# A change to a kernel

A Trainium2 kernel in raw Bass. Each change is traced through the code before it is run; then its result is given, and at the end why.

## The inputs

From the reference program:

~~~python
D_MODEL = 1024
BATCH = 1
SEQ = 512
DEPTH = 1
PLE_DIM = 256
SB_HEADS = 8
SB_HEAD_DIM = 64
SB_BLOCK = 128
RET_HEADS = 8
RET_QK_DIM = 64
RET_V_DIM = 128
RET_CHUNK = 128
ROPE_BASE = 10000.0
D_FF = 2816
CONV_WIDTH = 3
EPS = 1e-6
SB_W = SB_HEADS * SB_HEAD_DIM
RET_QK_W = RET_HEADS * RET_QK_DIM
RET_V_W = RET_HEADS * RET_V_DIM
IN_SPLITS = (SB_W, SB_W, SB_W, RET_QK_W, RET_QK_W, RET_V_W, RET_V_W, D_MODEL, D_MODEL)
D_IN = SB_W * 3 + RET_QK_W * 2 + RET_V_W * 2 + D_MODEL * 2
kernel_name = "hybrid_stickbreak_retention_convglu_ple"
_drawn_inputs = setup_inputs
def setup_inputs(seed: int = 0) -> dict:
    key = jax.random.key(seed)
    ks = jax.random.split(key, 20)
    def nrm(k, shape, fan_in):
        return jax.random.normal(k, shape, jnp.float32) * (fan_in ** -0.5)
    def gain(k, shape):
        return 1.0 + 0.1 * jax.random.normal(k, shape, jnp.float32)
    L = DEPTH
    return {
        "x": jax.random.normal(ks[0], (BATCH, SEQ, D_MODEL), jnp.float32),
        "p": jax.random.normal(ks[1], (DEPTH, BATCH, SEQ, PLE_DIM), jnp.float32),
        "g_mix": gain(ks[2], (L, D_MODEL)),
        "w_in": nrm(ks[3], (L, D_MODEL, D_IN), D_MODEL),
        "sb_q_gain": gain(ks[4], (L, SB_HEADS, SB_HEAD_DIM)),
        "sb_k_gain": gain(ks[5], (L, SB_HEADS, SB_HEAD_DIM)),
        "ret_norm_gain": gain(ks[6], (L, RET_HEADS, RET_V_DIM)),
        "w_branch_sb": nrm(ks[7], (L, SB_W, D_MODEL), SB_W),
        "w_branch_ret": nrm(ks[8], (L, RET_V_W, D_MODEL), RET_V_W),
        "w_out": nrm(ks[9], (L, D_MODEL, D_MODEL), D_MODEL),
        "g_ffn": gain(ks[10], (L, D_MODEL)),
        "w_up": nrm(ks[11], (L, D_MODEL, 2 * D_FF), D_MODEL),
        "conv_w": nrm(ks[12], (L, CONV_WIDTH, D_FF), CONV_WIDTH),
        "conv_b": 0.02 * jax.random.normal(ks[13], (L, D_FF), jnp.float32),
        "w_down": nrm(ks[14], (L, D_FF, D_MODEL), D_FF),
        "g_ple": gain(ks[15], (L, D_MODEL)),
        "w_ple_gate": nrm(ks[16], (L, D_MODEL, D_MODEL), D_MODEL),
        "w_ple_proj": nrm(ks[17], (L, PLE_DIM, D_MODEL), PLE_DIM),
    }
def setup_inputs(seed=0):
    import zlib
    import numpy as np
    out = dict(_drawn_inputs(seed))
    spreads = {}
    factors = {'sb_q_gain': 3.773, 'sb_k_gain': 3.613, 'conv_b': 6.035, 'g_ple': 3.797}
    for name, (base, spread) in spreads.items():
        noise = np.random.default_rng([zlib.crc32(name.encode()), seed]).standard_normal(out[name].shape)
        drawn = base * np.exp(spread * noise) if base else spread * noise
        out[name] = __import__('jax').numpy.asarray(drawn.astype(out[name].dtype))
    for name, factor in factors.items():
        out[name] = (out[name] * factor).astype(out[name].dtype)
    return out
~~~

## The kernel

This version passes the check below. Parts that the changes do not touch are left out, as marked.

~~~python
from contextlib import ExitStack
import concourse.bass as bass
from concourse import mybir
F32 = mybir.dt.float32
F32R = mybir.dt.float32r
I32 = mybir.dt.int32
ALU = mybir.AluOpType
ACT = mybir.ActivationFunctionType
P = 128
SEQ = 512
D = 1024
KD = D // P
NT = SEQ // P
PAIRS = 4
FB = 2816 // P
# ... lines 16 to 26 left out
UP0 = OUT0 + KD
DOWN0 = UP0 + 2 * FB
# ... lines 29 to 32 left out
GATE_PAIRS = 5
UP_BLOCKS = (5, 7, 9, 11, 13, 15, 17)
DOWN_I = GATE_PAIRS + len(UP_BLOCKS)
PLE0 = DOWN0 + 3 * KD
PLET0 = DOWN0 + KD
# ... lines 38 to 50 left out
A_X = 0
# ... lines 52 to 56 left out
A_RS, A_ACC, A_CONV, A_C, A_SQR, A_U = 8, 9, 10, 12, 13, 16
# ... lines 58 to 60 left out
HALF = SEQ // 2
T_FORM = {1: 30, 2: 28, 4: 26}
A_SD = (10, 11, 12, 16)
A_SU = (13, 14, 15, 9)
A_USNAP = 17
# ... lines 66 to 71 stand in the diff
C_ONES, C_BLOCK, C_IDENT, C_NEGU, C_NEG1, C_MASK = range(6)
N_CONST = 6
G_MIX, G_FFN, G_PLE, G_RET, G_SBQ, G_SBK = 0, 8, 16, 24, 32, 36
N_GAIN = 40
def build(nc, xT, pT, w_in, w_a, w_b, w_out, w_up, w_down, w_pg, w_pp, g_mix, g_ffn, g_ple, g_ret, g_sbq, g_sbk,
          conv_w, conv_b, consts, decay, rope, outT):
    with ExitStack() as ctx:
        def sb(name, shape, dt):
            return ctx.enter_context(nc.sbuf_tensor(name, shape, dt))
        def sem(name):
            return ctx.enter_context(nc.semaphore(name))
        hi = sb("hi", [P, N_TILES, SEQ], F32R)
        lo = sb("lo", [P, N_TILES, SEQ], F32R)
        fs = sb("fs", [P, N_F32, SEQ], F32)
# ... lines 86 to 93 left out
        mrev = sb("mrev", [P, SEQ], F32)
# ... lines 95 to 97 left out
        cw = sb("cw", [P, 4, FB, 1], F32)
        eps = sb("eps", [P, 1], F32)
        eps_sq = sb("eps_sq", [P, 1], F32)
        bank = [ctx.enter_context(nc.psum_tensor(f"dense{b}", [P, SEQ], F32)) for b in range(3)]
        z = ctx.enter_context(nc.psum_tensor("z", [P, 2, SEQ], F32))
        aty = ctx.enter_context(nc.psum_tensor("aty", [P, 3, SEQ], F32))
        misc, ybank = aty[:, 0, :], aty[:, 2, :]
        bank += [aty[:, 1, :], aty[:, 2, :]]
        s_wdma = [sem(f"s_wdma{r}") for r in range(RING)]
        s_whi, s_wlo, s_used = sem("s_whi"), sem("s_wlo"), sem("s_used")
# ... lines 108 to 133 left out
        s_read = sem("s_read")
# ... lines 135 to 139 left out
        s_gsum, s_gthi, s_gtlo, s_dx = sem("s_gsum"), sem("s_gthi"), sem("s_gtlo"), sem("s_dx")
        s_prod, s_snap, s_comb = sem("s_prod"), sem("s_snap"), sem("s_comb")
        s_xt, s_rsq, s_rehi, s_relo, s_acc = sem("s_xt"), sem("s_rsq"), sem("s_rehi"), sem("s_relo"), sem("s_acc")
        s_rst, s_rln, s_rrs = sem("s_rst"), sem("s_rln"), sem("s_rrs")
        s_achi, s_aclo = sem("s_achi"), sem("s_aclo")
        s_w1hi, s_w1lo = sem("s_w1hi"), sem("s_w1lo")
# ... lines 146 to 152 stand in the diff
            return (A_T, A_T + 2, A_G, A_T + 2)[p]
        def first_square(t):
            return fs[:, (A_RS, A_FAC)[t], :]
# ... lines 156 to 159 left out
        def ple_gate_row(m):
            return fs[:, A_U + (1 if m == KD - 1 else 0), :]
        def width(i):
            return SEQ - P * i
        def read(tile):
            return tile - (OUT0 - 17)
# ... lines 166 to 177 left out
        def group_width(g):
            return (SEQ, SEQ, 2 * P)[g]
# ... lines 180 to 218 left out
        def quarter(t, row, col):
            return t[:, 4 * row:4 * row + 4, col * HALF:(col + 1) * HALF]
        def h_quarter(t, row, col):
            return quarter(t, row, col).rearrange("p (t u) n -> p t u n", u=2)
# ... lines 223 to 228 left out
        def weight_form(n, i):
            return fs[:, (A_S if i < GATE_PAIRS else A_SU if i < DOWN_I else A_SD)[n - 1], :].rearrange("p (k n) -> p k n", k=4)
        def g_part(t, row, col, part):
            k0 = T_G + 4 * row + 2 * part
            return t[:, k0:k0 + 2, col * HALF:(col + 1) * HALF]
        def up_next(n):
            return UP_BLOCKS[n + 1] - 1 if n + 1 < len(UP_BLOCKS) else FB - 4
        def up_copy(half):
            return fs[:, A_USNAP, half * HALF:(half + 1) * HALF]
        def two_halves(row):
            return fs[:, row, :].rearrange("p (u n) -> p u n", u=2)
        def down_k(c):
            return DOWN_K[DOWN_ORDER[c - DOWN0][1]]
        def down_banks(p):
# ... lines 243 to 248 stand in the diff
            return fs[:, A_SNAP, HALF:SEQ]
        def region(n):
            return (z[:, 0, 0:HALF], z[:, 1, 0:HALF], aty[:, 0, 0:HALF], aty[:, 1, 0:HALF])[n - 1]
        def gate_half(m, t, half):
            return fs[:, A_SG[m % 3] + t, half * HALF:(half + 1) * HALF]
# ... lines 254 to 257 left out
        def half_bank(m, half):
            return (z if m == KD - 2 else aty)[:, (0 if m == KD - 2 else 1) + half, 0:SEQ // 2]
        block = ctx.enter_context(nc.Block())
        @block.sync
        def _(sp):
# ... lines 263 to 266 left out
            def load_x(i):
                sp.dma_start(fs[:, A_X + 2 * i:A_X + 2 * i + 2, :], xT[:, 2 * i:2 * i + 2, :]).then_inc(s_x[i], 16)
# ... lines 269 to 294 left out
            def double(tile, done):
                for hd in range(2):
                    sp.dma_start(by_head(hd)[other(hd), tile, :].bitcast(F32), by_head(hd)[own(hd), tile, :].bitcast(F32)).then_inc(done, 16)
# ... lines 298 to 360 left out
            def store(m):
                sp.wait_ge(s_y, m + 1)
                sp.dma_start(outT[m], fs[:, A_X + m, :]).then_inc(s_out, 16)
# ... lines 364 to 376 left out
            sp.dma_start(outT[KD - 2], fs[:, A_X + KD - 2, :]).then_inc(s_out, 16)
            for half in range(2):
                cols = slice(half * SEQ // 2, (half + 1) * SEQ // 2)
                sp.wait_ge(s_y, KD + 1 + half)
                sp.dma_start(outT[KD - 1][:, cols], fs[:, A_X + KD - 1, cols]).then_inc(s_out, 16)
            sp.wait_ge(s_out, 16 * (KD + 1))
        @block.gpsimd
        def _(pool):
# ... lines 385 to 392 left out
            for n in H_ORDER[H_DVE:]:
# ... lines 394 to 396 left out
                nc.gpsimd.tensor_tensor(x, x, fs[:, A_RS, :], ALU.mult).then_inc(s_hf, 1)
        @block.tensor
        def _(pe):
# ... lines 400 to 404 left out
            def chunk(c, r, b, kt, tile0, hooks=None, k_first=0, last=True, before=None, halved=False, used=1):
# ... lines 406 to 410 left out
                for k in range(kt):
# ... lines 412 to 415 left out
                    if k == kt - 1:
                        ins.then_inc(s_used, used)
                    if hooks and k in hooks:
                        hooks[k]()
            def stat(w, src, done):
                return mm(misc, cst[:, w, :], fs[:, src, :], start=True, stop=True).then_inc(done, 1)
# ... lines 422 to 521 left out
            def r_values(j, g):
# ... lines 523 to 528 left out
                for i in r_group(g):
                    cols, row = slice(i * P, (i + 1) * P), slice(at, at + width(i))
# ... lines 531 to 536 left out
            def r_v(j, hooks, before):
                c = SLOTS * j + 7
                pe.wait_ge(s_wlo, c + 2)
                for step in range(2 * KD):
                    k, half = step // 2, step % 2
# ... lines 542 to 549 left out
                    if step == 2 * KD - 1:
                        ins.then_inc(s_used, 2)
# ... lines 552 to 628 left out
            def product(out, r, k0, moving, start):
# ... lines 630 to 632 left out
                ins.then_inc(s_prod, 1)
# ... lines 634 to 640 left out
            pe.wait_ge(s_read, 1)
            chunk(MERGE0 + 1, 1, 1, KD, T_H)
            pe.wait_ge(s_read, 2)
# ... lines 644 to 646 left out
            for m in range(2, KD - 1):
# ... lines 648 to 670 left out
                pe.wait_ge(s_read, 2 * m - 1)
                branch_a(c + 2, r3, 1, used=3)
                pe.wait_ge(s_read, 2 * m)
# ... lines 674 to 676 left out
            pe.wait_ge(s_read, 13)
            branch_b(OUT0 - 1, 1, 1)
            def tile(t, b, c, r, kt, tile0, **kw):
                pe.wait_ge(s_read, read(t) - 3)
# ... lines 681 to 698 left out
            def up_block(n):
# ... lines 700 to 707 left out
                product(region(1), r1, 4, moving_h(1, 0), False)
                pe.wait_ge(s_form, 5 * i + 3)
                product(region(3), r3, 0, moving_uform(2), True)
                pe.wait_ge(s_form, 5 * i + 4)
                pe.wait_ge(s_usnap, 2 * n + 2)
                product(region(2), r1, 0, moving_h(1, 1), False)
                pe.wait_ge(s_wlo, c + 2)
                product(region(4), r2, 4, moving_uform(4), True)
                pe.wait_ge(s_form, 5 * i + 5)
                pe.wait_ge(s_ucomb, 6 * n + 1)
                product(region(3), r2, 0, moving_uform(3), False)
            for f in range(1, UP_BLOCKS[-1] + 1):
                if f in UP_BLOCKS:
                    up_block(UP_BLOCKS.index(f))
                else:
                    up(2 * f, (UP0 + 2 * f) % 3, used=3 if f - 1 in UP_BLOCKS else 1)
                    up(2 * f + 1, (UP0 + 2 * f + 1) % 3)
            up(2 * UP_BLOCKS[-1] + 2, (UP0 + 2 * UP_BLOCKS[-1] + 2) % 3, used=3)
            for u in range(2 * UP_BLOCKS[-1] + 3, 2 * FB):
                up(u, (UP0 + u) % 3)
            def moving_g(row, col):
                return lambda t, k: t[:, T_G + 4 * row + k, col * HALF:(col + 1) * HALF]
            def moving_gform(n):
                if n == 3:
                    return moving_g(0, 1)
                return lambda t, k: t[:, T_GFORM[n] + k // 2, (k % 2) * HALF:(k % 2 + 1) * HALF]
            def down_plain(c, b, **kw):
                t = DOWN_ORDER[c - DOWN0][1]
                chunk(c, c % RING, b, DOWN_K[t], T_G + sum(DOWN_K[:t]), k_first=(0 if t == 1 else DOWN_K[1]),
                      last=(t == 2), **kw)
            def down_products(p):
                i, c = DOWN_I + p, down_first(p)
                r1, r2, r3 = c % RING, (c + 1) % RING, (c + 2) % RING
# ... lines 741 to 747 stand in the diff
                pe.wait_ge(s_gtlo, 4)
# ... lines 749 to 755 stand in the diff
                pe.wait_ge(s_wlo, c + 2)
# ... lines 757 to 763 stand in the diff
                pe.wait_ge(s_read, read(DOWN0) - 3 if p < 2 else read(DOWN0 + 2 * p - 4))
                down_plain(c, top, used=3 if p else 1)
                pe.wait_ge(s_read, read(DOWN0 + 1) - 3 if p < 2 else read(DOWN0 + 2 * p - 3))
                down_plain(c + 1, bottom)
                down_plain(c + 2, top, before=None if p else {4: (s_glo, FB - 1), 5: (s_glo, FB)})
# ... lines 769 to 777 left out
            def ple_tile(at, q, kt, tile0, **kw):
                tile(PLET0 + at, (PLET0 + q) % 3, PLE0 + at, q % 3, kt, tile0, **kw)
# ... lines 780 to 784 left out
            def half_tile(m, half):
                at = ple_place(m)[1]
                cols = slice(half * SEQ // 2, (half + 1) * SEQ // 2)
                pe.wait_ge(s_wlo, PLE0 + at + 1)
                for k in range(PB):
                    ins = split3(half_bank(m, half), w_hi[at % 3][:, k, :], w_lo[at % 3][:, k, :],
# ... lines 791 to 798 left out
        def _(act):
            def run(out, src, func, done, **kw):
                return nc.scalar.activation(out, src, func, **kw).then_inc(done, 1)
# ... lines 802 to 806 left out
            def high(third, r, kt=8, first=False):
                act.wait_ge(s_wdma[r], 16 * (third + 1))
                if not first:
                    act.wait_ge(s_used, 3 * third + r - 2)
                nc.scalar.copy(w_hi[r][:, 0:kt, :], w_f[r][:, 0:kt, :]).then_inc(s_whi, 1)
# ... lines 812 to 816 left out
            def first_square_of(t):
                act.wait_ge(s_used, t + 1)
# ... lines 819 to 828 left out
            nc.scalar.copy(w_hi[1][:, 0:4, :], w_f[1][:, 0:4, :]).then_inc(s_w1hi, 1)
            nc.scalar.copy(w_hi[1][:, 4:8, :], w_f[1][:, 4:8, :]).then_inc(s_whi, 1)
# ... lines 831 to 836 left out
            def evac(j, s):
                act.wait_ge(s_used, SLOTS * j + s + 1)
# ... lines 839 to 846 left out
                nc.scalar.copy(dst, bank[s % 3][:, :]).then_inc(s_evac, 1)
# ... lines 848 to 888 left out
            def zero_half(tile):
                act.wait_ge(s_used, RAW_X)
# ... lines 891 to 897 left out
            def high_rv(j, half):
                act.wait_ge(s_used, SLOTS * j + 9)
                nc.scalar.copy(rv_rows(hi, half), rv_bank(half)).then_inc(s_vhi, 1)
            def high_y(j):
                act.wait_ge(s_yf, j + 1)
                nc.scalar.copy(hi[:, bass.ds(T_YR + 2 * j, 2), :], fs[:, A_Y:A_Y + 2, :]).then_inc(s_yrhi, 1)
            def r_high(j, g):
# ... lines 905 to 909 left out
                nc.scalar.copy(r_pair(hi, g), z[:, :, 0:r_width(g)]).then_inc(s_rahi, 1)
            def y_raw(j):
                act.wait_ge(s_vr, 3 * j + 3)
                nc.scalar.copy(fs[:, A_Y:A_Y + 2, :], aty[:, 1:3, :]).then_inc(s_yraw, 1)
# ... lines 914 to 916 left out
            def y_square_high(j):
                act.wait_ge(s_ysq, j + 1)
                nc.scalar.copy(yq(hi), norm_y_pair()).then_inc(s_yqhi, 1)
# ... lines 920 to 926 left out
            def y_out(j, hd):
# ... lines 928 to 930 left out
                nc.scalar.copy(fs[:, A_YE + hd, :], ybank).then_inc(s_ysraw, 1)
# ... lines 932 to 935 left out
            def y_high(j):
                act.wait_ge(s_ysadd, 2 * j + 2)
                nc.scalar.copy(hi[:, T_YS + j, :], fs[:, A_YE, :]).then_inc(s_yshi, 1)
# ... lines 939 to 1067 left out
            def raw_gate(n):
                act.wait_ge(s_used, GATE0 + n + 1)
                nc.scalar.copy(fs[:, A_SG[n // 2] + n % 2, :], bank[n % 3][:, :]).then_inc(s_gate, 1)
# ... lines 1071 to 1092 left out
            def high_form(n, done):
                act.wait_ge(s_tsum, done)
                nc.scalar.copy(form(hi, n), form_raw(n)).then_inc(s_thi, 1)
# ... lines 1096 to 1103 left out
            def high_merged(m, ring):
                act.wait_ge(s_madd, m + 1)
                nc.scalar.copy(hi[:, T_M + m, :], fs[:, A_SG[ring], :]).then_inc(s_mhi, 1)
            def high_weight_form(i, n, count, r, k0):
                act.wait_ge(s_ssum, 4 * i + count)
                nc.scalar.copy(w_hi[r][:, k0:k0 + 4, :], weight_form(n, i)).then_inc(s_shi, 1)
            def high_last_quarter(c):
                r = c % RING
                act.wait_ge(s_wdma[r], 16 * (c // RING + 1))
                act.wait_ge(s_used, c - 1)
                nc.scalar.copy(w_hi[r][:, 4:8, :], w_f[r][:, 4:8, :]).then_inc(s_whi, 1)
            def high_behind(c, product, kt):
                act.wait_ge(s_wdma[c % RING], 16 * (c // RING + 1))
                act.wait_ge(s_prod, product)
                nc.scalar.copy(w_hi[c % RING][:, 0:kt, :], w_f[c % RING][:, 0:kt, :]).then_inc(s_whi, 1)
            def first_forms(i, c):
                act.wait_ge(s_used, c - 1)
                high_weight_form(i, 1, 1, (c + 1) % RING, 0)
                high_last_quarter(c + 1)
            def plain_gate(t):
                act.wait_ge(s_used, MERGE0 + t + 1)
# ... lines 1125 to 1135 left out
            for m in range(2, KD - 1):
                i, c = m - 2, MERGE0 + 4 * (m - 1)
                r1, r2, r3 = c % RING, (c + 1) % RING, (c + 2) % RING
                act.wait_ge(s_used, c)
                high_weight_form(i, 2, 3, r3, 4)
                act.wait_ge(s_prod, 7 * i + 1)
# ... lines 1142 to 1145 left out
                nc.scalar.copy(p1_copy(), region(1)).then_inc(s_snap, 1)
# ... lines 1147 to 1149 left out
                act.wait_ge(s_prod, 7 * i + 2)
                nc.scalar.copy(p5_copy(), region(2)).then_inc(s_snap, 1)
                high_weight_form(i, 3, 2, r2, 0)
                act.wait_ge(s_prod, 7 * i + 3)
# ... lines 1154 to 1166 left out
            act.dma_start(fs[:, A_X:A_X + 8, :], xT).then_inc(s_xt, 16)
# ... lines 1168 to 1172 left out
            def residual(t, n, col):
                act.wait_ge(s_read, read(t))
                x = fs[:, A_X + n, :]
                run(hi[:, T_H + n, :], x, ACT.Identity, s_rehi, scale=gain[:, col + n, :])
                run(fs[:, A_SQR, :], x, ACT.Square, s_rsq)
            def high_acc(n):
                act.wait_ge(s_acc, KD * n)
                nc.scalar.copy(hi[:, t_acc(n), :], fs[:, A_ACC, :]).then_inc(s_achi, 1)
# ... lines 1181 to 1194 left out
            def conv(f):
                act.wait_ge(s_read, read(UP0 + 2 * f))
                run(fs[:, A_C, :], fs_flat[:, A_CONV * SEQ + 2:A_CONV * SEQ + 2 + SEQ], ACT.Identity, s_c0,
                    scale=cw[:, 2, f, :], bias=cw[:, 3, f, :])
            def gelu(f):
# ... lines 1200 to 1206 stand in the diff
                    n, cols = 4 * h_row + 2 * part + u, slice(col * HALF, (col + 1) * HALF)
                    ins = nc.scalar.activation(fs[:, row, u * HALF:(u + 1) * HALF], fs[:, A_X + n, cols], ACT.Identity,
                                               scale=gain[:, G_FFN + n, :])
                ins.then_inc(s_uwhole, 1)
            residual(OUT0 + 7, 7, G_FFN)
            high((UP0 + 2) // 3, (UP0 + 2) % 3)
            high_acc(1)
            whole_h(17, 0, 1, 0)
            high((UP0 + 3) // 3, (UP0 + 3) % 3)
# ... lines 1216 to 1221 left out
            high((UP0 + 4) // 3, (UP0 + 4) % 3)
# ... lines 1223 to 1225 left out
            def up_step(f, forms=None, behind=None):
                c = UP0 + 2 * f
# ... lines 1228 to 1234 left out
                if f < FB - 1:
                    up_ahead(c + 4)
                gelu(f)
            def up_entry(n):
                f, c = UP_BLOCKS[n] - 1, UP0 + 2 * UP_BLOCKS[n]
# ... lines 1240 to 1242 left out
                act.wait_ge(s_used, c)
                high_weight_form(i, 2, 3, r3, 0)
                act.wait_ge(s_prod, 7 * i + 1)
                nc.scalar.copy(up_copy(0), region(1)).then_inc(s_usnap, 1)
                high_weight_form(i, 4, 4, r1, 0)
                act.wait_ge(s_prod, 7 * i + 2)
                nc.scalar.copy(up_copy(1), region(2)).then_inc(s_usnap, 1)
# ... lines 1250 to 1265 left out
            def high_uform(n, part, row, done):
                act.wait_ge(s_usum, done)
                nc.scalar.copy(hi[:, T_UFORM[n] + part, :], fs[:, row, :]).then_inc(s_uthi, 1)
# ... lines 1269 to 1291 left out
            for part in range(2):
# ... lines 1293 to 1295 left out
                nc.scalar.copy(hi[:, T_GFORM[1] + part, :], fs[:, a, :]).then_inc(s_gthi, 1)
                act.wait_ge(s_gsum, 8 * part + 5)
                nc.scalar.copy(g_part(hi, 0, 1, part), two_halves(b)).then_inc(s_gthi, 1)
# ... lines 1299 to 1301 left out
            def residual_ple(n):
                act.wait_ge(s_acc, KD + n)
                residual(DOWN0 + n, n, G_PLE)
            down_ahead(DOWN0 + 2)
            high_g(FB - 1)
            down_ahead(DOWN0 + 3)
            act.wait_ge(s_used, DOWN0)
            for n, at in ((2, 0), (4, 2)):
                for part in range(2):
                    act.wait_ge(s_gsum, 8 * part + (6 if n == 2 else 8))
                    nc.scalar.copy(hi[:, T_GFORM[n] + part, :], fs[:, A_GF[part][at], :]).then_inc(s_gthi, 1)
            def down_weights(p):
                i, c = DOWN_I + p, down_first(p)
                r1, r2, r3 = c % RING, (c + 1) % RING, (c + 2) % RING
                high(c // RING, r1)
# ... lines 1317 to 1327 stand in the diff
                    down_ahead(c - 1)
                    act.wait_ge(s_gtlo, 8)
                    act.dma_start(fs[:, A_P:A_P + PB, :], pT).then_inc(s_p, 16)
                if p == 2:
# ... lines 1332 to 1337 stand in the diff
                    residual_ple(2 * p + 1)
            i, c = DOWN_I + 3, down_first(3)
            down_weights(3)
            residual_ple(4)
            residual_ple(5)
# ... lines 1343 to 1349 stand in the diff
                high((PLE0 + at) // 3, at % 3, PB if at in (ple_place(m)[1] for m in range(KD)) else 8)
            def ple_gate(m):
                act.wait_ge(s_read, read(PLET0 + ple_place(m)[0]))
# ... lines 1353 to 1365 left out
        def _(dve):
            def tt(out, a, b, op, done):
                return nc.vector.tensor_tensor(out, a, b, op).then_inc(done, 1)
            def stt(out, a, scalar, b, op0, op1, done):
                return nc.vector.scalar_tensor_tensor(out=out, in0=a, scalar=scalar, in1=b, op0=op0,
                                                      op1=op1).then_inc(done, 1)
# ... lines 1372 to 1377 left out
            nc.vector.memset(mrev[:, 0:SEQ], 0.0).then_inc(s_cr, 1)
            def raw_split(k):
                dve.wait_ge(s_xhi, k + 1)
                stt(lo[:, T_X0 + k, :], fs[:, A_X + k, :], gain[:, G_MIX + k, :], hi[:, T_X0 + k, :], ALU.mult,
# ... lines 1382 to 1419 left out
            def scaled_gain():
                dve.wait_ge(s_gain, 16 * 5)
                g8 = gain[:, G_SBQ:G_SBQ + PAIRS, 0]
                nc.vector.tensor_scalar(g8, g8, 0.125, None, ALU.mult).then_inc(s_cr, 1)
# ... lines 1424 to 1430 left out
            def evac_x(s):
                dve.wait_ge(s_used, s + 1)
# ... lines 1433 to 1441 left out
                nc.vector.tensor_tensor(fs[:, dst, :], bank[s % 3][:, :], fs[:, A_RS, :],
                                        ALU.mult).then_inc(s_evac, 3 if s == 2 else 1)
# ... lines 1444 to 1488 left out
            def decayed(j, t):
                raw = fs[:, A_RAW + (3 + t) % 2, :]
                if t == 0:
                    dve.wait_ge(s_dec, 32 * (j + 1))
                    nc.vector.reciprocal(rfac[:, :], fs[:, A_FAC, SEQ - 1:SEQ]).then_inc(s_recip, 1)
# ... lines 1494 to 1499 left out
            def low_rot(j, t):
                dve.wait_ge(s_rhi, 2 * j + t + 1)
                if t == 0 and isinstance(j, int):
                    dve.wait_ge(s_used, RAW_X)
# ... lines 1504 to 1510 left out
            def low_rv(j, half):
                dve.wait_ge(s_vhi, 3 * j + 2 + half)
# ... lines 1513 to 1539 left out
            def sb_weights(j, g):
# ... lines 1541 to 1545 left out
                def scan(hd, to, width, last):
                    skip = 1 if to == 0 else 0
                    nc.vector.tensor_tensor_scan(fs[:, A_CP + hd, to + skip:to + width],
                                                 z[:, hd, last - skip:last - width:-1],
                                                 mrev[:, skip:width], 0.0, ALU.mult, ALU.max).then_inc(s_scan, 1)
# ... lines 1551 to 1704 left out
            def low_form(n, done):
                dve.wait_ge(s_thi, done)
# ... lines 1707 to 1749 left out
            def branch(m, t, used, b, ring):
                g = fs[:, A_SG[ring] + t, :]
                dve.wait_ge(s_used, used)
                tt(g, bank[b][:, :], g, ALU.mult, s_read)
            def merge(m, ring):
                g0, g1 = fs[:, A_SG[ring], :], fs[:, A_SG[ring] + 1, :]
                dve.wait_ge(s_read, 2 * m + 2)
# ... lines 1757 to 1781 left out
            for m in range(2, KD - 1):
# ... lines 1783 to 1791 left out
                dve.wait_ge(s_prod, 7 * i + 4)
                dve.wait_ge(s_snap, 2 * i + 1)
                tt(gate_half(m + 1, 0, 1), region(3), p1_copy(), ALU.add, s_comb)
                dve.wait_ge(s_prod, 7 * i + 5)
# ... lines 1796 to 1798 left out
                dve.wait_ge(s_prod, 7 * i + 7)
# ... lines 1800 to 1828 left out
            def residual(n, phase, col, used, b):
                x = fs[:, A_X + n, :]
                dve.wait_ge(s_used, used)
                tt(x, x, bank[b][:, :], ALU.add, s_read)
                at = KD * phase + n + 1
                dve.wait_ge(s_rehi, at)
                stt(lo[:, T_H + n, :], x, gain[:, col + n, :], hi[:, T_H + n, :], ALU.mult, ALU.subtract,
# ... lines 1836 to 1840 left out
                else:
                    dve.wait_ge(s_acc, at - 1)
                    tt(acc, acc, sq, ALU.add, s_acc)
# ... lines 1844 to 1855 left out
            a_pad = fs_flat[:, A_CONV * SEQ:A_CONV * SEQ + SEQ + 2]
            cv, rs = fs[:, A_C, :], fs[:, A_RS, :]
            def gate_path(f, b):
                dve.wait_ge(s_used, UP0 + 2 * f + 1)
                tt(a_pad[:, 2:], bank[b][:, :], rs, ALU.mult, s_read)
            def convolve(f):
                dve.wait_ge(s_c0, f + 1)
# ... lines 1863 to 1877 stand in the diff
                tt(lo[:, T_G + f, :], u, hi[:, T_G + f, :], ALU.subtract, s_glo)
            residual(7, 0, G_FFN, OUT0 + 8, (OUT0 + 7) % 3)
            low((UP0 + 2) // 3, (UP0 + 2) % 3)
# ... lines 1881 to 1883 left out
            low((UP0 + 3) // 3, (UP0 + 3) % 3)
            dve.wait_ge(s_rrs, 1)
            gate_path(0, UP0 % 3)
            convolve(0)
            def second_sum(n):
                i = GATE_PAIRS + n
                dve.wait_ge(s_prod, 7 * i + 4)
                dve.wait_ge(s_usnap, 2 * n + 1)
                dve.wait_ge(s_c2, UP_BLOCKS[n])
                tt(a_pad[:, 2 + HALF:], region(3), up_copy(0), ALU.add, s_ucomb)
            def gate_block(n):
                i = GATE_PAIRS + n
                dve.wait_ge(s_prod, 7 * i + 3)
                tt(a_pad[:, 2:2 + HALF], region(1), rs[:, 0:HALF], ALU.mult, s_ucomb)
                dve.wait_ge(s_prod, 7 * i + 5)
                dve.wait_ge(s_ucomb, 6 * n + 1)
                tt(a_pad[:, 2 + HALF:], region(2), a_pad[:, 2 + HALF:], ALU.add, s_ucomb)
                dve.wait_ge(s_ucomb, 6 * n + 3)
                tt(a_pad[:, 2 + HALF:], a_pad[:, 2 + HALF:], rs[:, HALF:SEQ], ALU.mult, s_read)
            def value_block(n):
                i, f = GATE_PAIRS + n, UP_BLOCKS[n]
                u = fs[:, A_U, :]
                dve.wait_ge(s_prod, 7 * i + 7)
                tt(u[:, 0:HALF], region(3), up_copy(0), ALU.add, s_ucomb)
                dve.wait_ge(s_usnap, 2 * n + 2)
                dve.wait_ge(s_ucomb, 6 * n + 4)
                tt(u[:, HALF:SEQ], u[:, 0:HALF], up_copy(1), ALU.add, s_ucomb)
# ... lines 1911 to 1929 stand in the diff
                up_ahead(c + 3)
                gate_path(f, c % 3)
                if behind:
                    behind()
                convolve(f)
            def up_entry(n):
                f, c = UP_BLOCKS[n] - 1, UP0 + 2 * UP_BLOCKS[n]
# ... lines 1937 to 1943 stand in the diff
                low_last_quarter(c + 1)
                low_weight_form(i, 2, 2, r3, 0)
                low_weight_form(i, 4, 3, r1, 0)
                gate_path(f, (c - 2) % 3)
                low_weight_form(i, 3, 4, r2, 0)
                convolve(f)
            def up_block(n):
                f, c = UP_BLOCKS[n], UP0 + 2 * UP_BLOCKS[n]
# ... lines 1952 to 1958 stand in the diff
                convolve(f)
            def up_round(n):
                up_entry(n)
# ... lines 1962 to 1964 left out
            def h_form(row, x, y, wholes, done):
                if wholes:
                    dve.wait_ge(s_uwhole, wholes)
                if done:
                    dve.wait_ge(s_usum, done)
                tt(fs[:, row, :], fs[:, x, :], fs[:, y, :], ALU.subtract, s_usum)
            def low_uform(n, part, row, done):
                dve.wait_ge(s_uthi, done)
                tt(lo[:, T_UFORM[n] + part, :], fs[:, row, :], hi[:, T_UFORM[n] + part, :], ALU.subtract, s_utlo)
            def whole_g(row, h_row, col, part):
                tt(two_halves(row), g_part(hi, h_row, col, part), g_part(lo, h_row, col, part), ALU.add, s_gsum)
            def g_difference(row, x, y, done):
                dve.wait_ge(s_gsum, done)
                tt(fs[:, row, :], fs[:, x, :], fs[:, y, :], ALU.subtract, s_gsum)
# ... lines 1979 to 2002 left out
            for part in range(2):
                a, b, e = A_GF[part]
                base = 8 * part
                def first_wholes():
                    dve.wait_ge(s_glo, UP_BLOCKS[-1])
# ... lines 2008 to 2014 left out
                def first_lows():
# ... lines 2016 to 2018 left out
                    tt(g_part(lo, 0, 1, part), two_halves(b), g_part(hi, 0, 1, part), ALU.subtract, s_gtlo)
# ... lines 2020 to 2025 left out
                g_difference(e, e, a, base + 7)
            def down_ahead(c):
                low(c // RING, c % RING, down_k(c))
# ... lines 2029 to 2036 stand in the diff
                for part in range(2):
                    dve.wait_ge(s_gthi, 4 + (0 if n == 2 else 2) + part + 1)
# ... lines 2039 to 2070 stand in the diff
                stt(lo[:, T_H + n, :], x, gain[:, G_PLE + n, :], hi[:, T_H + n, :], ALU.mult, ALU.subtract,
                    s_relo)
                dve.wait_ge(s_rsq, at)
                acc, sq = fs[:, A_ACC, :], fs[:, A_SQR, :]
                if n == 0:
                    nc.vector.tensor_copy(acc, sq).then_inc(s_acc, 1)
                else:
                    dve.wait_ge(s_acc, at - 1)
                    tt(acc, acc, sq, ALU.add, s_acc)
            def down_weights(p):
                i, c = DOWN_I + p, down_first(p)
                r1, r2, r3 = c % RING, (c + 1) % RING, (c + 2) % RING
                dve.wait_ge(s_wdma[r1], 16 * (c // RING + 1))
                weight_sums(i, c)
                low_first_weights(c)
# ... lines 2086 to 2098 stand in the diff
                    down_ahead(c - 1)
# ... lines 2100 to 2106 stand in the diff
                    rest(2 * p + 1)
            down_weights(3)
# ... lines 2109 to 2118 stand in the diff
            down_low(PLE0 + 1)
            def ple_ahead(at):
                low((PLE0 + at) // 3, at % 3, PB if at in (ple_place(m)[1] for m in range(KD)) else 8)
            def ple_gate(m):
                at = ple_place(m)[0]
                dve.wait_ge(s_used, PLE0 + at + 1)
                if 1 <= m < KD - 1:
                    dve.wait_ge(s_y, m)
                tt(ple_gate_row(m), bank[(PLET0 + at) % 3][:, :], rs, ALU.mult, s_read)
            def ple_out(m):
                at = ple_place(m)[1]
                x, t = fs[:, A_X + m, :], ple_gate_row(m)
                dve.wait_ge(s_pg, m + 1)
                dve.wait_ge(s_used, PLE0 + at + 1)
                tt(t, bank[(PLET0 + at) % 3][:, :], t, ALU.mult, s_read)
                dve.wait_ge(s_read, read(PLET0 + at))
                tt(x, x, t, ALU.add, s_y)
            def ple_out_half(m, half):
                n = 2 * (m - (KD - 2)) + half + 1
                cols = slice(half * SEQ // 2, (half + 1) * SEQ // 2)
                x, t = fs[:, A_X + m, cols], ple_gate_row(m)[:, cols]
                dve.wait_ge(s_pg, m + 1)
                dve.wait_ge(s_half, n)
                tt(t, half_bank(m, half), t, ALU.mult, s_halfm)
                dve.wait_ge(s_halfm, n)
                tt(x, x, t, ALU.add, s_y)
# ... lines 2145 to 2162 left out
def _constants(np):
# ... lines 2164 to 2176 left out
    half = i % 32
# ... lines 2178 to 2220 left out
~~~

## The check

Each version is built for the chip and then run in the instruction-level simulator with its race detector on. The run must end, and the outputs must be finite and agree with the reference within bounds. A version can fail by a data race, a semaphore race, a deadlock, NaN or inf, wrong values, a read of memory that it has not written, or a refusal by the build. The simulator fills memory that was never written with NaN and refuses most reads of bytes that still belong to an earlier tile.

## Change 1, to the kernel above

~~~diff
--- before.py
+++ after.py
@@ -66,6 +66,7 @@
 T_UFORM = {1: 24, 2: 28, 3: 26, 4: 30}
 A_GF = ((14, 17, 15), (9, 17, 13))
 T_GFORM = {1: 30, 2: 4, 4: 6}
+A_DT = 17
 N_F32 = 18
 H_DVE = 4
 H_ORDER = (0, 1, 2, 4, 3, 5, 6, 7)
@@ -146,7 +147,8 @@
         s_qdup, s_rdup, s_zero = sem("s_qdup"), sem("s_rdup"), sem("s_zero")
         s_fsq, s_fsqlo, s_xvar, s_fvar = sem("s_fsq"), sem("s_fsqlo"), sem("s_xvar"), sem("s_fvar")
         s_halo, s_c0, s_c1, s_c2, s_gelu = sem("s_halo"), sem("s_c0"), sem("s_c1"), sem("s_c2"), sem("s_gelu")
-        s_g, s_ghi, s_glo = sem("s_g"), sem("s_ghi"), sem("s_glo")
+        s_ghi, s_glo = sem("s_ghi"), sem("s_glo")
+        s_dcopy, s_dscale = sem("s_dcopy"), sem("s_dscale")
         s_cw, s_p, s_phi, s_plo = sem("s_cw"), sem("s_p"), sem("s_phi"), sem("s_plo")
         s_pg, s_y, s_out = sem("s_pg"), sem("s_y"), sem("s_out")
         def x_squares(p):
@@ -243,6 +245,10 @@
             return ((0, 1), (3, 4))[p % 2]
         def down_first(p):
             return DOWN0 + 6 * p + (4 if p < 3 else 3)
+        def down_rows(row):
+            return mrev[:, :] if row else fs[:, A_DT, :]
+        def down_half(row, half):
+            return down_rows(row)[:, half * HALF:(half + 1) * HALF]
         def p1_copy():
             return fs[:, A_SNAP, 0:HALF]
         def p5_copy():
@@ -741,7 +747,8 @@
                 top, bottom = (bank[b] for b in down_banks(p))
                 pe.wait_ge(s_form, 5 * i + 1)
                 if p:
-                    pe.wait_ge(s_dx, 4 * p)
+                    pe.wait_ge(s_dx, 2 * p)
+                    pe.wait_ge(s_dcopy, 4 * p)
                 product(region(1), r1, 0, moving_g(0, 0), True)
                 product(top[:, 0:HALF], r1, 4, moving_g(1, 0), False)
                 pe.wait_ge(s_form, 5 * i + 2)
@@ -749,7 +756,7 @@
                 product(region(2), r2, 0, moving_gform(1), True)
                 pe.wait_ge(s_form, 5 * i + 3)
                 pe.wait_ge(s_gtlo, 6)
-                pe.wait_ge(s_dx, 4 * p + 1)
+                pe.wait_ge(s_dcopy, 4 * p + 1)
                 product(region(1), r3, 0, moving_gform(2), False)
                 pe.wait_ge(s_form, 5 * i + 4)
                 product(top[:, HALF:SEQ], r1, 0, moving_g(1, 1), False)
@@ -757,7 +764,7 @@
                 pe.wait_ge(s_gtlo, 8)
                 product(bottom[:, 0:HALF], r2, 4, moving_gform(4), False)
                 pe.wait_ge(s_form, 5 * i + 5)
-                pe.wait_ge(s_dx, 4 * p + 2)
+                pe.wait_ge(s_dcopy, 4 * p + 3)
                 product(region(1), r2, 0, moving_gform(3), False)
             def down_pair(p):
                 c, (top, bottom) = DOWN0 + 6 * p, down_banks(p)
@@ -1200,7 +1207,7 @@
                 act.wait_ge(s_c2, f + 1)
                 run(fs[:, A_C, :], fs[:, A_C, :], ACT.Gelu_apprx_tanh, s_gelu)
             def high_g(f):
-                act.wait_ge(s_g, f + 1)
+                act.wait_ge(s_read, read(UP0 + 2 * f + 1))
                 nc.scalar.copy(hi[:, T_G + f, :], fs[:, A_U, :]).then_inc(s_ghi, 1)
             def whole_h(row, h_row, col, part):
                 for u in range(2):
@@ -1317,11 +1324,20 @@
                 first_forms(i, c)
                 act.wait_ge(s_used, c)
                 high_weight_form(i, 2, 3, r3, 0)
+                if p:
+                    act.wait_ge(s_read, read(DOWN0 + 2 * p - 1))
                 act.wait_ge(s_prod, 7 * i + 1)
+                nc.scalar.copy(down_half(0, 0), region(1)).then_inc(s_dcopy, 1)
                 high_weight_form(i, 4, 4, r1, 0)
                 act.wait_ge(s_prod, 7 * i + 3)
+                nc.scalar.copy(down_half(1, 1), region(2)).then_inc(s_dcopy, 1)
                 high_weight_form(i, 3, 2, r2, 0)
+                act.wait_ge(s_prod, 7 * i + 4)
+                nc.scalar.copy(down_half(0, 1), region(1)).then_inc(s_dcopy, 1)
                 high_behind(c + 2, 7 * i + 4, down_k(c + 2))
+            def last_copy(p):
+                act.wait_ge(s_prod, 7 * (DOWN_I + p) + 7)
+                nc.scalar.copy(down_half(1, 0), region(1)).then_inc(s_dcopy, 1)
             for p in range(3):
                 i, c = DOWN_I + p, down_first(p)
                 if p == 1:
@@ -1332,6 +1348,7 @@
                     down_ahead(c - 1)
                 down_weights(p)
                 high_behind(c + 3, 7 * i + 5, down_k(c + 3))
+                last_copy(p)
                 high_behind(c + 4, 7 * i + 7, down_k(c + 4))
                 if p < 2:
                     residual_ple(2 * p)
@@ -1343,7 +1360,7 @@
             high_behind(PLE0, 7 * i + 5, 8)
             act.wait_ge(s_p, 16)
             nc.scalar.copy(hi[:, T_P:T_P + PB, :], fs[:, A_P:A_P + PB, :]).then_inc(s_phi, 1)
-            act.wait_ge(s_prod, 7 * i + 6)
+            last_copy(3)
             residual_ple(6)
             high_behind(PLE0 + 1, 7 * i + 7, PB)
             def ple_ahead(at):
@@ -1863,15 +1880,10 @@
                 stt(cv, a_pad[:, 1:SEQ + 1], cw[:, 1, f, :], cv, ALU.mult, ALU.add, s_c1)
                 dve.wait_ge(s_c1, f + 1)
                 stt(cv, a_pad[:, 0:SEQ], cw[:, 0, f, :], cv, ALU.mult, ALU.add, s_c2)
-            def value_path(f, b):
-                u = fs[:, A_U, :]
+            def gated(f, b):
                 dve.wait_ge(s_used, UP0 + 2 * f + 2)
-                tt(u, bank[b][:, :], rs, ALU.mult, s_read)
-            def gated(f):
-                u = fs[:, A_U, :]
                 dve.wait_ge(s_gelu, f + 1)
-                dve.wait_ge(s_read, read(UP0 + 1 + 2 * f))
-                tt(u, u, cv, ALU.mult, s_g)
+                tt(fs[:, A_U, :], bank[b][:, :], cv, ALU.mult, s_read)
             def low_g(f):
                 u = fs[:, A_U, :]
                 dve.wait_ge(s_ghi, f + 1)
@@ -1911,19 +1923,19 @@
                 dve.wait_ge(s_ucomb, 6 * n + 5)
                 tt(u[:, 0:HALF], region(4), u[:, 0:HALF], ALU.add, s_ucomb)
                 dve.wait_ge(s_ucomb, 6 * n + 6)
-                tt(u, u, rs, ALU.mult, s_read)
+                dve.wait_ge(s_gelu, f + 1)
+                tt(u, u, cv, ALU.mult, s_read)
             def up_ahead(c):
                 low(c // RING, c % RING)
             def value(f):
                 if f in UP_BLOCKS:
                     value_block(UP_BLOCKS.index(f))
                 else:
-                    value_path(f, (UP0 + 1 + 2 * f) % 3)
+                    gated(f, (UP0 + 1 + 2 * f) % 3)
             def up_step(f, between=None, behind=None):
                 c = UP0 + 2 * f
                 up_ahead(c + 2)
                 value(f - 1)
-                gated(f - 1)
                 if between:
                     between()
                 low_g(f - 1)
@@ -1937,7 +1949,6 @@
                 i, r1, r2, r3 = GATE_PAIRS + n, c % RING, (c + 1) % RING, (c + 2) % RING
                 low_first_weights(c)
                 value(f - 1)
-                gated(f - 1)
                 weight_sums(i, c)
                 low_g(f - 1)
                 low_weight_form(i, 1, 1, r2, 0)
@@ -1952,7 +1963,6 @@
                 value(f - 1)
                 second_sum(n)
                 up_ahead(c + 2)
-                gated(f - 1)
                 gate_block(n)
                 low_g(f - 1)
                 up_ahead(c + 3)
@@ -2029,8 +2039,7 @@
             def down_low(c):
                 low(c // RING, c % RING, 8 if c == PLE0 else PB if c > PLE0 else down_k(c))
             down_ahead(DOWN0 + 2)
-            value_path(FB - 1, (DOWN0 - 1) % 3)
-            gated(FB - 1)
+            gated(FB - 1, (DOWN0 - 1) % 3)
             low_g(FB - 1)
             down_ahead(DOWN0 + 3)
             for n, at in ((2, 0), (4, 2)):
@@ -2039,32 +2048,49 @@
                     tt(lo[:, T_GFORM[n] + part, :], fs[:, A_GF[part][at], :], hi[:, T_GFORM[n] + part, :],
                        ALU.subtract, s_gtlo)
             dve.wait_ge(s_glo, FB)
-            def x_first(p, half, prod, done):
-                i, m = DOWN_I + p, 2 * p
-                x = fs[:, A_X + m, half * HALF:(half + 1) * HALF]
-                dve.wait_ge(s_prod, 7 * i + prod)
-                if done:
-                    dve.wait_ge(s_dx, 4 * p + done)
-                tt(x, region(1), x, ALU.add, s_dx)
-            def both(t):
-                return t.unsqueeze(1).broadcast_to([P, 2, HALF])
-            def x_second_halves(p):
-                i, m = DOWN_I + p, 2 * p
-                x = fs[:, A_X + m:A_X + m + 2, HALF:SEQ]
-                dve.wait_ge(s_prod, 7 * i + 3)
-                dve.wait_ge(s_dx, 4 * p + 2)
-                tt(x, both(region(2)), x, ALU.add, s_dx)
+            def scale_row(row, done):
+                dve.wait_ge(s_dscale, done)
+                tt(down_rows(row), down_rows(row), rs, ALU.mult, s_dscale)
+            def x_first_row(p):
+                i, x = DOWN_I + p, fs[:, A_X + 2 * p, :]
+                right, row = down_half(0, 1), down_rows(0)
+                dve.wait_ge(s_dcopy, 4 * p + 3)
+                tt(right, region(2), right, ALU.add, s_dx)
+                dve.wait_ge(s_prod, 7 * i + 5)
+                dve.wait_ge(s_dx, 2 * p + 1)
+                tt(row, bank[down_banks(p)[0]][:, :], row, ALU.add, s_dscale)
+                scale_row(0, 4 * p + 1)
+                dve.wait_ge(s_dscale, 4 * p + 2)
+                tt(x, x, row, ALU.add, s_read)
+            def second_row_products(p):
+                right = down_half(1, 1)
+                dve.wait_ge(s_prod, 7 * (DOWN_I + p) + 7)
+                dve.wait_ge(s_dcopy, 4 * p + 2)
+                tt(right, region(1), right, ALU.add, s_dx)
             def x_second_row(p):
-                i, m = DOWN_I + p, 2 * p
-                x = two_halves(A_X + m + 1)
-                dve.wait_ge(s_prod, 7 * i + 7)
-                dve.wait_ge(s_dx, 4 * p + 3)
-                tt(x, both(region(1)), x, ALU.add, s_dx)
-            def x_bank(p, row):
-                i, x = DOWN_I + p, fs[:, A_X + 2 * p + row, :]
-                dve.wait_ge(s_prod, 7 * i + (5, 7)[row])
-                dve.wait_ge(s_dx, 4 * p + (3, 4)[row])
-                tt(x, x, bank[down_banks(p)[row]][:, :], ALU.add, s_read)
+                x, row = fs[:, A_X + 2 * p + 1, :], down_rows(1)
+                second_row_products(p)
+                dve.wait_ge(s_dx, 2 * p + 2)
+                dve.wait_ge(s_dcopy, 4 * p + 4)
+                tt(row, bank[down_banks(p)[1]][:, :], row, ALU.add, s_dscale)
+                scale_row(1, 4 * p + 3)
+                dve.wait_ge(s_dscale, 4 * p + 4)
+                tt(x, x, row, ALU.add, s_read)
+            def last_row_products():
+                x, row = fs[:, A_X + KD - 1, :], down_rows(1)
+                second_row_products(3)
+                dve.wait_ge(s_dx, 8)
+                dve.wait_ge(s_dcopy, 16)
+                scale_row(1, 14)
+                dve.wait_ge(s_dscale, 15)
+                tt(x, x, row, ALU.add, s_dscale)
+            def last_row_rest():
+                x, row = fs[:, A_X + KD - 1, :], down_rows(0)
+                dve.wait_ge(s_used, PLE0)
+                dve.wait_ge(s_read, read(DOWN0 + KD - 2))
+                tt(row, bank[down_banks(3)[1]][:, :], rs, ALU.mult, s_dscale)
+                dve.wait_ge(s_dscale, 17)
+                tt(x, x, row, ALU.add, s_read)
             def rest(n):
                 x, at = fs[:, A_X + n, :], KD + n + 1
                 dve.wait_ge(s_rehi, at)
@@ -2086,13 +2112,10 @@
                 low_weight_form(i, 1, 1, r2, 0)
                 low_last_quarter(c + 1)
                 low_weight_form(i, 2, 2, r3, 0)
-                x_first(p, 0, 1, 0)
                 low_weight_form(i, 4, 3, r1, 0)
                 low_weight_form(i, 3, 4, r2, 0)
-                x_first(p, 1, 4, 1)
-                x_second_halves(p)
                 down_low(c + 2)
-                x_bank(p, 0)
+                x_first_row(p)
             for p in range(3):
                 c = down_first(p)
                 if p:
@@ -2100,7 +2123,6 @@
                 down_weights(p)
                 down_low(c + 3)
                 x_second_row(p)
-                x_bank(p, 1)
                 down_low(c + 4)
                 if p < 2:
                     rest(2 * p)
@@ -2109,10 +2131,9 @@
             rest(4)
             rest(5)
             down_low(PLE0)
-            x_second_row(3)
+            last_row_products()
             rest(6)
-            dve.wait_ge(s_used, PLE0)
-            x_bank(3, 1)
+            last_row_rest()
             dve.wait_ge(s_phi, 1)
             tt(lo[:, T_P:T_P + PB, :], fs[:, A_P:A_P + PB, :], hi[:, T_P:T_P + PB, :], ALU.subtract, s_plo)
             rest(7)
~~~

### Trace

1. Hunks in order.
 - `A_DT = 17` names row 17 of `fs`.
 - `s_g` goes; `s_dcopy` and `s_dscale` come.
 - `down_rows`/`down_half` give row 0 = `fs` row 17, row 1 = `mrev`.
 - PE `down_products`: the waits on `s_dx` become `s_dx` 2p with `s_dcopy` 4p, 4p+1, 4p+3.
 - `high_g` waits on `s_read`.
 - ACT `down_weights`: three copies from `region(1)`, `region(2)`, `region(1)`, and a wait on `s_read`; `last_copy` adds a fourth.
 - DVE: `value_path` and the old `gated` merge, without `rs`; `value_block` multiplies by `cv`.
 - DVE up steps lose the separate `gated(f - 1)`.
 - DVE down: the direct adds into x become row sums, a multiply by `rs`, and an add into x.
 - Row 7 is split into `last_row_products` and `last_row_rest`.

2. Algebra of the moved factor. Formerly u = bank·rs·cv; now u = bank·cv. `rs` varies along the free (token) axis, and the down product contracts over features, so multiplying each down row by `rs` afterwards is equal. The g sums and differences need care, because forms mix token halves. In rows 0 to 6 they recombine as plain products per quarter before scaling, so the factor is applied after recombination there. Values agree if the recombination is right.

3. Recombination. Product order is 1: `region(1)` start; 2: top left; 3: `region(2)`; 4: `region(1)` accumulated; 5: top right; 6: bottom left; 7: `region(1)` accumulated. Old sums: row 0 left takes region(1) after 1; row 0 right takes region(1) after 4 and region(2); row 1 takes region(1) after 7 in both halves, and region(2) on the right. New copies: (0,0) after 1, (1,1) = region(2) after 3, (0,1) after 4, (1,0) after 7. `x_first_row` adds region(2) to (0,1), `second_row_products` adds region(1) to (1,1). The same terms land in each quarter; the banks are added before the scale.

4. Accumulation overwrites the copied value: is each copy taken first? Product 4 waits `s_dcopy, 4 * p + 1`, the first copy. Product 7 waits 4p+3, the copy after 4. Product 1 of the next p waits `s_dx, 2 * p` (both DVE region reads) and `s_dcopy, 4 * p` (all four copies). p=1 needs 2 and 4, p=3 needs 6 and 12; the totals reached by then are the same.

5. Counts of `s_dscale`. p=0: bank add 1, scale waits 1 and gives 2, second bank add 3, scale waits 3 and gives 4. p=2 ends at 12. p=3: 13, 14, then `scale_row(1, 14)` gives 15, the x add 16, the bank product 17, wait 17, final add on `s_read`. `s_dx` for p=3 gives 7 and 8; `dve.wait_ge(s_dx, 8)` is met. `s_dcopy` reaches 16 with `last_copy(3)`. Every target is met.

6. Row 17 and `mrev` as scratch. Could p=0's copy into row 17 strike g-form data? `A_GF` uses 17 as b. The late g lows read indices 0 and 2, rows 14, 15, 9, 13. Row 17's DVE readers precede `down_weights(0)`, and product 1 needs `s_form` from a later DVE instruction; VectorE is strict FIFO by the Trainium skill's tensor-engine page. ACT's own reads of row 17 precede its copy. `mrev`'s printed uses are the memset and the scan, long earlier. `A_P`'s definition is left out; rows 0–13 and 16 are live there, and the PLE gate takes 16 and 17, which leaves 14 and 15. For p≥1 ACT waits `read(DOWN0 + 2 * p - 1)`, the second x add of p-1, which is after the last read of both rows.

7. `last_row_rest` overwrites row 17 after `s_read` of row 6, the last reader. `ple_gate_row(7)` is row 17 too, written later, behind `rest(7)`'s wait for `s_rehi` 16, which ACT's `residual_ple(7)` raises after the `s_read` of row 7. Both are ordered.

8. `rs` lifetime: row 8 is not in `A_SD`, `A_SQR` or `A_ACC`. A new `rs` needs all eight squares, and `rest(7)` follows `last_row_rest`. `rs` is still the FFN one.

9. Up path. `gated` waits `s_used` 2f+2 and `s_gelu` f+1, and writes `A_U` after `low_g(f-1)`, which waited `s_ghi`. One `s_read` replaces one, so tile numbers hold, and `high_g` at `read(UP0 + 2f + 1)` means u is finished. Does ACT `conv(f+1)` overwrite `cv` early? It waits the gate read of f+1, later on DVE than `gated(f)`. `value_block` waits `s_gelu` and its last `s_ucomb`, 6n+6.

10. Deadlock in DVE `up_block`: `value(f - 1)` now waits the gelu of f-1 before `second_sum`, whose `s_ucomb` 6n+1 gates product 7. Gelu needs `s_c2`, from `convolve` at the end of the DVE entry, already issued. ACT's remaining order in that entry is left out. A cycle needs ACT to wait, ahead of that gelu, on product 7 or on other DVE work behind `value(f - 1)`; the printed lines show none. In a plain step ACT's `up_ahead(c + 4)` waits only for chunk c+1, which needs no later DVE work.

11. Deadlock in down: ACT copy 1 waits product 1, which needs form 1 (DVE, earlier). Copy 3 follows `high_weight_form(i, 3, 2, ...)`, fed by the earlier `weight_sums`. DVE `x_first_row` waits copy 3 and product 5; neither waits for it. `last_copy` waits product 7, which waits copy 3. ACT's `s_read` wait at p≥1 is met by `x_second_row(p-1)`, which needs only `last_copy(p-1)`, already issued. It drains.

12. Bank sharing. After product 7, ACT `last_copy` reads `region(1)` and DVE `second_row_products` reads `region(1)`, waiting only `s_dcopy, 4 * p + 2`. Nothing orders these two reads. The Trainium skill's PSUM page says ACT-read with DVE-read on one bank and quadrant raises a collision on the chip. Neither writes, so no memory ordering is violated and simulated values stay right; whether the simulator's detector counts two reads is not stated. The region(2) reads are ordered, since `x_first_row` waits 4p+3.

13. Operands: each DVE `tensor_tensor` has at most one PSUM input, all fp32, and ACT writes fp32 SBUF. No space is added beyond semaphores.

14. Weighing. Values, counts and scratch rows close. The riskiest access is the pair of unordered reads of `region(1)` after product 7: no line closes it against a bank check, but a detector of conflicting writes has nothing to flag. Second is the unseen ACT order around gelu. The likeliest forecast is a pass, with a PSUM bank conflict as the main alternative.

Verdict before the run: it passes the check (chance of passing: 64 in 100).

### Result

The version failed with a data race.

~~~text
PsumBankConflict: PSUM bank conflict (core 0): DVE READ(z) and the earlier Activation READ(z) both use PSUM bank 3, partitions 0-31, and nothing orders them: the earlier instruction is Activation instruction #583 and engine DVE is only synchronized with Activation instructions through #582.
Prior Instruction I-6483 : ACT TensorCopy wait:S[s_prod]>=91 out=[dt.float32@mrev_set:[[512, 128], [1, 256]]] in=[dt.float32@z_set:[[1024, 128], [1, 256]]]  update:S[s_dcopy]++1
Current Instruction I-8277 : DVE TensorTensor wait:S[s_dcopy]>=2 out=[dt.float32@mrev_set+256:[[512, 128], [1, 256]]] in=[dt.float32@z_set:[[1024, 128], [1, 256]], dt.float32@mrev_set+256:[[512, 128], [1, 256]]] op=AluOpType.add  update:S[s_dx]++1
~~~

## Trying a fix

Step 12 found it. The prior instruction, with `s_prod` >= 91 (7 * 12 + 7), is `last_copy(0)`; the current one is `second_row_products(0)`, whose `s_dcopy` >= 2 leaves the fourth copy uncounted. DVE must wait for 4p+4 before reading `region(1)`; `last_row_products` shares that line.

~~~diff
--- before.py
+++ after.py
@@ -2066,5 +2066,5 @@
                 right = down_half(1, 1)
                 dve.wait_ge(s_prod, 7 * (DOWN_I + p) + 7)
-                dve.wait_ge(s_dcopy, 4 * p + 2)
+                dve.wait_ge(s_dcopy, 4 * p + 4)
                 tt(right, region(1), right, ALU.add, s_dx)
             def x_second_row(p):
~~~

The fourth copy carries the increment to 4p+4, so DVE reads `region(1)` only after ACT has finished. `last_copy` needs product 7 and no DVE work behind this wait, and both callers already waited for that count a little later, so no new cycle arises. Copies of `region(2)` are ordered by 4p+3. The remaining risk is a later fault hidden by the first, in the last row or the left-out PLE lines; a pass is likely. Chance of passing: 86 in 100.

The patched version passed the check.

The check passes, which confirms the order of the two `region(1)` reads as sufficient there; the patched version was not run on a chip. The patch cures the fault for every p, since `last_row_products` calls the same helper. It gives up only the freedom of VectorE's add to run before or beside `last_copy`. The later waits for 4p + 4 and 16 are now redundant.

## Why change 1 failed

The rule is in the Trainium skill's PSUM page: two engines may not use one bank and quadrant at the same time, read against read included. Before the change only DVE read `region(1)` in the printed down lines, so its queue kept those reads apart.

A chip is exposed too: the page measures ScalarE read with VectorE read raising `PSUM_COLLISION`, with mostly wrong data for colliding readers, when the accesses overlap. Whether they overlap here was not run.

The trace in hindsight. Step 12 found the exact pair, "Nothing orders these two reads", and cited the collision rule, then set it aside: "Neither writes, so no memory ordering is violated". Step 14 repeated this as "a detector of conflicting writes has nothing to flag". Step 12 left open whether the detector counts two reads, and step 14 kept a bank conflict as the main alternative; the mistake is the weighing, which treated the open question as a likely pass. The check's text does not say which accesses it counts, but the PSUM page says "reads against reads included". Taking that rule as the test turns step 12 into a forecast of failure on every p.

Step 6 reasons to rows 14 and 15 for `A_P`, whose definition is not printed; that is a guess, not a closing. The patched version's pass shows no failure there. Step 3's last clause, "the banks are added before the scale", is false for row 7: `last_row_products` scales the product sums without the bank, and `last_row_rest` multiplies the bank by `rs` on its own and adds it. The value is the same, so this did not cause the failure. The counts in steps 4 and 5 recount correctly.

To carry over. When a change adds an access by one engine to a PSUM bank that another engine also uses in the same quadrant, a read beside a read included, check that a wait or a chain of waits puts one access after the other has completed. A wait on the other's semaphore at the count which that access brings, or at a later count, is enough.
